# A change to a kernel

A Trainium2 kernel in raw Bass. Each change is traced through the code before it is run; then its result is given, and at the end why.

## The inputs

From the reference program:

~~~python
D_MODEL = 1024
BATCH = 1
SEQ = 256
DEPTH = 2
N_MIXERS = 2
N_MLSTM_LAYERS = (DEPTH + N_MIXERS - 1) // N_MIXERS
N_ATTN_LAYERS = DEPTH // N_MIXERS
MLSTM_HEADS = 4
MLSTM_QK_DIM = D_MODEL // (2 * MLSTM_HEADS)
MLSTM_V_DIM = D_MODEL // MLSTM_HEADS
MLSTM_CHUNK = 128
MLSTM_N_GATES = 4 * MLSTM_HEADS
MLSTM_IN_WIDTH = 2 * MLSTM_HEADS * MLSTM_QK_DIM + 2 * D_MODEL + MLSTM_N_GATES
FGATE_BIAS_LO = 3.0
FGATE_BIAS_HI = 6.0
ATTN_HEAD_DIM = 64
ATTN_Q_HEADS = D_MODEL // ATTN_HEAD_DIM
ATTN_KV_HEADS = 4
ATTN_GROUP = ATTN_Q_HEADS // ATTN_KV_HEADS
WINDOW = 128
ATTN_BLOCK = 128
ATTN_IN_WIDTH = (ATTN_Q_HEADS + 2 * ATTN_KV_HEADS) * ATTN_HEAD_DIM
ROPE_THETA = 10000.0
D_FF = -(-(8 * D_MODEL) // (3 * 256)) * 256
EPS = 1e-6
DEPTH_2 = 1
N_META = 16
BLOCK_Q = 128
RMS_EPS = 1e-6
MLA_HEADS = 16
MLA_Q_RANK = 256
MLA_KV_RANK = 128
MLA_NOPE_DIM = 64
MLA_ROPE_DIM = 32
MLA_V_DIM = 64
MLA_WIDTH = MLA_HEADS * MLA_V_DIM
FOX_HEADS = 16
FOX_HEAD_DIM = 64
def setup_inputs(seed=0):
    out = dict(first_inputs(seed))
    for name, value in second_inputs(seed + 1).items():
        if name != "x":
            out[name + "_2"] = value
    return out
def setup_inputs(seed=0):
    import zlib
    import numpy as np
    out = dict(_drawn_inputs(seed))
    spreads = {}
    factors = {'mlstm_norm_w': 3.129, 'attn_sink': 40.634, 'norm_ffn_w': 3.12}
    for name, (base, spread) in spreads.items():
        noise = np.random.default_rng([zlib.crc32(name.encode()), seed]).standard_normal(out[name].shape)
        drawn = base * np.exp(spread * noise) if base else spread * noise
        out[name] = __import__('jax').numpy.asarray(drawn.astype(out[name].dtype))
    for name, factor in factors.items():
        out[name] = (out[name] * factor).astype(out[name].dtype)
    return out
~~~

## The kernel

This version passes the check below. Parts that the changes do not touch are left out, as marked.

~~~python
from contextlib import ExitStack
import numpy as np
import concourse.bass as bass
from concourse import mybir
from concourse.alu_op_type import AluOpType as ALU
F32 = mybir.dt.float32
F32R = mybir.dt.float32r
I32 = mybir.dt.int32
ACT = mybir.ActivationFunctionType
AX = mybir.AxisListType.X
P = 128
R = 2
S = P * R
M = 16
L = M + S
D = 1024
KT = D // P
CH = 512
EPS = 1e-6
NEG = -1e30
H0, DK, DV = 4, 128, 256
VW = DV + 2
# ... lines 23 to 26 left out
C_MQ, C_MK, C_MV, C_MO, C_MOUT = 0, 1, 2, 4, 6
C_FFN = (8, 24)
C_AKV, C_AQ, C_AOUT = 19, 20, 22
C_C0, C_FK, C_FQ, C_FV, C_ZM, C_GA, C_BRM, C_ZF, C_GB, C_BRF, C_OUT = 35, 36, 38, 40, 42, 43, 46, 48, 49, 52, 54
N_CHUNKS = 56
STRIDE = {"zm": 2, "ga": 2, "zf": 2, "gb": 2}
# ... lines 33 to 36 left out
for _name, _n in (("norm_mix0", 8), ("norm_mix1", 8), ("norm_ffn0", 8), ("norm_ffn1", 8), ("mlstm_norm", 8),
                  ("pre_norm", 8), ("norm_final", 8), ("q_norm", 2), ("kv_norm", 1), ("b_gate", 4), ("fox_b", 1), ("inv_freq", 1),
                  ("sign", 1), ("sink", 16)):
    PC[_name] = _at
    _at += _n
N_PC = _at
L0_CONST = 2 * P + H0 * P
# ... lines 44 to 51 left out
RIDERS += token_major("fv", ts=(0, 1, 2)) + token_major("zm", (0,)) + token_major("ga", (0,))
RIDERS += token_major("zm", (1,)) + token_major("ga", (1,)) + token_major("brm") + token_major("zf", (0,)) + token_major("gb", (0,))
RIDERS += [[] for _ in range(2 * NH - len(RIDERS))]
MLA_TURNS = {RIDERS.index([("zm", j // 2, 1)]) + 1 + j % 2: (2 * j, 2 * j + 1) for j in range(4)}
TAIL_KEYS = [("zf", 1, r) for r in range(R)] + [("gb", 1, r) for r in range(R)] + [("brf", c, r) for c in range(2) for r in range(R)]
def acc_plan():
    keys = [("gates",)]
    keys += [("mq", b) for b in range(4)] + [("mk", b) for b in range(4)]
    keys += [(n, c, r) for n in ("mv", "mo", "mout") for c in range(2) for r in range(R)]
# ... lines 61 to 63 left out
    keys += [("aout", c, r) for c in range(2) for r in range(R)]
# ... lines 65 to 74 left out
    assert len(set(keys)) == len(keys)
    return {k: n for n, k in enumerate(keys)}
TAIL_TURNS = {0: (0, 1), 1: (2, 3), 3: (4, 5)}
USE = acc_plan()
AQ_RIDERS = (1, 4, 7, 10)
AOUT_SPLITS = (1, 4)
# ... lines 81 to 87 stand in the diff
for _j in range(2):
    LAST[("fv", _j, 2)] = C_FV + _j
del LAST[("brf", 1, 1)]
ZN = {k: i for i, k in enumerate([("zm", c, r) for c in range(2) for r in range(R)] + [("zf", c, r) for c in range(2) for r in range(R)])}
def z_count(i):
    return i + 1 + (4 if i >= 4 else 0)
ST = {}
_at = 0
for _name, _n in ST_TILES.items():
    ST[_name] = _at
# ... lines 98 to 100 left out
def two_blocks(nc, w_main, w_side, params, rows, c_l0, c_l1, c_b2, ident_d, x_d, meta_d, pos_d, out_d):
    ctx = ExitStack()
    with ctx:
        def sb(name, shape, dt=F32):
            return ctx.enter_context(nc.sbuf_tensor(name, shape, dt))
        def sem(name):
            return ctx.enter_context(nc.semaphore(name))
        bank = [ctx.enter_context(nc.psum_tensor(f"bank{i}", [P, 512], F32)) for i in range(8)]
# ... lines 109 to 112 left out
        w_raw = sb("w_raw", [P, 2, 4, CH])
        w_hi = sb("w_hi", [P, 2, KT, CH], F32R)
        w_lo = sb("w_lo", [P, 2, KT, CH], F32R)
# ... lines 116 to 123 left out
        ident = sb("ident", [P, P])
        par = sb("par", [P, N_PC])
        stat = sb("stat", [P, 32])
# ... lines 127 to 130 left out
        def ar(off, *shape):
            n = int(np.prod(shape))
            v = arena[:, off:off + n]
            names = "abcd"[:len(shape)]
            if len(shape) == 1:
                return v
            return v.rearrange(f"p ({' '.join(names)}) -> p {' '.join(names)}", **dict(zip(names[1:], shape[1:])))
# ... lines 138 to 145 left out
        XN = ar(4224, R, D)
        mqT, mkT, m_kn = ar(0, H0, S), ar(1024, H0, S), ar(2048, R, H0, DK)
        v_aug, o_gate = ar(6272, R, H0, VW), ar(8336, R, D)
        l0c = ar(10384, L0_CONST)
        m_mask = l0c[:, 0:2 * P].rearrange("p (a b) -> p a b", a=2)
        m_sel = l0c[:, 2 * P:].rearrange("p (a b) -> p a b", a=H0)
        g_rows = ar(11152, 4, S)
        row_a, row_b, row_c, row_m, row_n = (ar(12176 + 512 * i, 2, S) for i in range(5))
        row_i, row_e, row_w = ar(14736, 2, P), ar(14992, 2, S), ar(15504, 2, P)
        row_1 = ar(3072, 2, S)
        mcol = ar(15760, 40)
# ... lines 157 to 163 stand in the diff
        cosT, sinT, a_o = ar(14720, S), ar(14976, S), ar(6272, R, D)
        a_sw, a_tmp, ang = ar(8320, 2, S), ar(8832, 2, S), ar(9344, 3, S)
        pos_i = ar(11648, S).bitcast(I32)
        a_sm, a_pt = ar(10112, 2, R, S), ar(11136, 4, P)
        fkT, fqT, f_v, f_vm = ar(0, 8, L), ar(2176, 8, S), s_raw[:, :, :], ar(6272, D)
        kT, v_m, v_mm = ar(7296, NH, L), ar(11648, R, D), ar(13696, D)
        o_fox, y_mix = ar(7296, R, D), ar(9344, R, D)
        q_h, sm, pt = ar(14720, 2, S), ar(15232, 2, 416), ar(16064, 640)
        b2c, b2k = ar(16704, L + S), ar(15232, L + P)
        c_mask, q_tab, k_tab, k_sum = b2c[:, 0:L], b2c[:, L:], b2k[:, 0:L], b2k[:, L:]
        cn, cqn = ar(7296, 3, KC0), ar(7296 + 3 * KC0, 3, 384)
        hm, um, m_tmp = ar(11904, D), ar(12928, D), ar(3328, KT, M)
        sq = ar(11648, R, D)
        gain_u, scale_u, half_u = pcol("norm_mix0", 0, KT), small[:, 32:34], small[:, 34:36]
        kp, f_row = ar(2560, L), ar(2832, 4, L)
        o_mla = XN
# ... lines 180 to 182 left out
        row_g = ar(6272, D)
        w_landed = [sem("w_landed0"), sem("w_landed1")]
        w_hi_ok, w_lo_ok = sem("w_hi_ok"), sem("w_lo_ok")
        s_landed = [sem("s_landed0"), sem("s_landed1")]
        s_hi_ok, s_lo_ok, s_used = sem("s_hi_ok"), sem("s_lo_ok"), sem("s_used")
        acc_ready = [sem("acc_ready0"), sem("acc_ready1")]
        acc_free = [sem("acc_free0"), sem("acc_free1")]
        tp_ready, st_hi_ok, st_lo_ok = sem("tp_ready"), sem("st_hi_ok"), sem("st_lo_ok")
        xn_ready = sem("xn_ready")
        h_ready, h_half = sem("h_ready"), sem("h_half")
        av_ok = sem("av_ok")
        um_ok, um_ps, um_g, um_hi, um_lo, ru_ok, ru_ps, rrow_ok = (
            sem(n) for n in ("um_ok", "um_ps", "um_g", "um_hi", "um_lo", "ru_ok", "ru_ps", "rrow_ok"))
        hg_ok = sem("hg_ok")
        rs_ok, rb_ps = sem("rs_ok"), sem("rb_ps")
        ss_ok = sem("ss_ok")
        in_landed, meta_landed, c0_landed, c1_landed, c2_landed = (
            sem("in_landed"), sem("meta_landed"), sem("c0_landed"), sem("c1_landed"), sem("c2_landed"))
        pos_landed, rowg_landed = sem("pos_landed"), [sem("rowg_landed0"), sem("rowg_landed1")]
        silu_ok, g_tp, g_hi_ok, g_lo_ok = sem("silu_ok"), sem("g_tp"), sem("g_hi_ok"), sem("g_lo_ok")
        zero_ok = sem("zero_ok")
        out_landed = sem("out_landed")
        def landed(i):
            return 16 * (i + 1)
        block = ctx.enter_context(nc.Block())
        gr_ok, fa_ok, fe_ok, rows_ok, mc_ps, mc_ok = (sem(n) for n in ("gr_ok", "fa_ok", "fe_ok", "rows_ok", "mc_ps", "mc_ok"))
# ... lines 209 to 214 stand in the diff
        k_ok = sem("k_ok")
        f_ps, f1_ok, f2_ok, ncum_ok, kpe_ps, kp_ok, kr_ps = (
            sem(n) for n in ("f_ps", "f1_ok", "f2_ok", "ncum_ok", "kpe_ps", "kp_ok", "kr_ps"))
        th_ok, z_ok = sem("th_ok"), sem("z_ok")
        A1, A2, A3 = 0, NH, 2 * NH
        @block.sync
        def _(sp):
# ... lines 222 to 233 left out
            sp.dma_start(ident[:, :], ident_d).then_inc(in_landed, 16)
# ... lines 235 to 263 left out
            sp.dma_start(out_d.rearrange("(r p) d -> p r d", p=P), XN).then_inc(out_landed, 16)
            sp.wait_ge(out_landed, 16)
        @block.gpsimd
        def _(pool):
            pool.memset(stat[:, :], 1.0)
            pool.memset(zero_r.bitcast(F32), 0.0).then_inc(zero_ok, 1)
            pool.memset(row_1[0:H0, :, :], 1.0)
# ... lines 271 to 276 stand in the diff
            pool.dma_start(pos_i[:, :], pos_d.to_broadcast([P, S])).then_inc(pos_landed, 16)
            pool.wait_ge(h_ready, 3)
            pool.dma_start(b2c, c_b2[:, 0:L + S]).then_inc(c2_landed, 16)
            pool.dma_start(b2k, c_b2[:, L + S:]).then_inc(c2_landed, 16)
            pool.dma_start(row_g, rows[0]).then_inc(rowg_landed[0], 16)
# ... lines 282 to 284 left out
        def _(pe):
# ... lines 286 to 289 left out
            def acc_wait(key):
                n = USE[key]
                if n >= 2:
                    pe.wait_ge(acc_free[n % 2], n // 2)
                return acc[n % 2]
            def done(ins, key):
                ins.then_inc(acc_ready[USE[key] % 2], 1)
            def tok_cols(t):
                return slice(0, P) if t == 2 else slice(M + t * P, M + (t + 1) * P)
            def part_a(c, key, t, k0, k1, sh=x_hi, sl=x_lo, n0=0, n1=CH, moved=0):
                bank_ = acc_wait(key) if k0 == 0 else acc[USE[key] % 2]
                cols = tok_cols(t)
                if moved:
                    cols = slice(cols.start - moved, cols.stop - moved)
                for k in range(k0, k1):
                    if k % 4 == 0:
                        pe.wait_ge(w_lo_ok, 2 * c + k // 4 + 1)
                    ins = mm3(bank_[:, 0:n1 - n0], sh[:, k, cols], sl[:, k, cols],
                              w_hi[:, c % 2, k, n0:n1], w_lo[:, c % 2, k, n0:n1], k == 0, k == KT - 1)
                if k1 == KT:
                    done(ins, key)
            def part_b(c, key, b, t0, k0=0, k1=KT):
                bank_ = acc_wait(key) if k0 == 0 else acc[USE[key] % 2]
# ... lines 313 to 319 left out
            def evacuated(*keys):
                for key in keys:
                    pe.wait_ge(acc_free[USE[key] % 2], USE[key] // 2 + 1)
            def to_stationary(name, src, sem_, value, meta=None, ks=None):
                if sem_ is not None:
                    pe.wait_ge(sem_, value)
                for k in range(ST_TILES[name]) if ks is None else ks:
# ... lines 327 to 330 left out
                    if meta is not None:
                        pe.transpose(b[:, 0:M], meta(k), ident[0:M, 0:M])
                    for r in range(R):
                        ins = pe.transpose(b[:, M + r * P:M + (r + 1) * P], src(r, k), ident[:, :])
# ... lines 335 to 350 left out
            def xn(r, k):
                return XN[:, r, k * P:(k + 1) * P]
            pe.wait_ge(in_landed, 48)
            def gates_product(k):
                b = acc[USE[("gates",)] % 2]
# ... lines 356 to 363 left out
            def tiles_a(c, key, r, n0=0, n1=CH):
                return lambda k: part_a(c, key, r, k, k + 1, n0=n0, n1=n1)
            def tiles_b(c, key, b):
                return lambda k: part_b(c, key, b, M, k, k + 1)
            streamed("x0", xn, rows_ready(1), [gates_product, tiles_b(C_MQ, ("mq", 0), 0)])
            for b in range(1, 4):
                part_b(C_MQ, ("mq", b), b, M)
            for b in range(4):
                part_b(C_MK, ("mk", b), b, M)
# ... lines 373 to 386 stand in the diff
                    a = (d * R + r) * H0
                    pe.transpose(bank[5][:, a:a + H0], row_c[0:H0, d, r * P:(r + 1) * P], ident[0:H0, 0:H0])
                    pe.transpose(bank[5][:, 16 + a:16 + a + H0], row_e[0:H0, d, r * P:(r + 1) * P], ident[0:H0, 0:H0])
# ... lines 390 to 398 stand in the diff
                    pe.wait_ge(t_ok, hh)
                    pe.wait_ge(ei_ok, hh)
                pe.matmul(bank[3][:, :], m_sel[0:H0, hh, :], row_n[0:H0, :, :].rearrange("p a b -> p (a b)"),
                          start=True, stop=True).then_inc(bc_ps, 1)
# ... lines 403 to 414 stand in the diff
                    if n:
                        pe.wait_ge(c_ok, n)
# ... lines 417 to 436 stand in the diff
            def mixer_out(name, c, st, src, value, ffn_st, sem_):
                streamed(st, src, {0: lambda: pe.wait_ge(sem_, value)}, [tiles_a(c, (name, 0, r), r) for r in range(R)])
                part_a(c + 1, (name, 1, 0), 0, 0, KT)
                evacuated((name, 0, 1))
                to_stationary(ffn_st, residual_rows, None, 0, ks=range(2))
                part_a(c + 1, (name, 1, 1), 1, 0, KT)
            mixer_out("mout", C_MOUT, "m_out", xn, 2, "f0", xn_ready)
            def ffn(layer, mixer):
                name, c0, u0 = f"ffn{layer}", C_FFN[layer], U_DOWN[layer]
                n0 = USE[(name, 0, 0)]
                def up(f, j, transposes):
                    slot = (c0 + j) % 2
                    for r in range(R):
                        b_ = (n0 + r) % 2
                        pe.wait_ge(acc_free[b_], (n0 + r) // 2 + f)
# ... lines 452 to 460 left out
                def turn(f):
                    for r in range(R):
                        pe.wait_ge(acc_free[(n0 + r) % 2], (n0 + r) // 2 + f + 1)
                    for ks in range(2):
                        for r in range(R):
                            ins = pe.transpose(bank[2][:, ks * S + r * P:ks * S + (r + 1) * P],
                                               ffn_nat[:, 1, r, ks * P:(ks + 1) * P], ident[:, :])
                    ins.then_inc(g_tp, 1)
                def down(f, first=False, final=False):
                    pe.wait_ge(g_lo_ok, FB * layer + f + 1)
                    if final:
                        pe.wait_ge(s_lo_ok, u0 + 2 * f + 2)
                        for cc in range(2):
                            for ks in range(2):
                                slot = (u0 + ks) % 2
                                for r in range(R):
                                    ins = mm3(bank[4 + 2 * r + cc][:, :], ffh[:, ks, r * P:(r + 1) * P],
                                              ffl[:, ks, r * P:(r + 1) * P], s_hi[:, slot, cc * CH:(cc + 1) * CH],
                                              s_lo[:, slot, cc * CH:(cc + 1) * CH], False, ks == 1)
                            ins.then_inc(s_used, 1)
                        return
                    for ks in range(2):
                        slot = (u0 + ks) % 2
                        pe.wait_ge(s_lo_ok, u0 + 2 * f + ks + 1)
                        for r in range(R):
                            for cc in range(2):
                                ins = mm3(bank[4 + 2 * r + cc][:, :], ffh[:, ks, r * P:(r + 1) * P],
                                          ffl[:, ks, r * P:(r + 1) * P], s_hi[:, slot, cc * CH:(cc + 1) * CH],
                                          s_lo[:, slot, cc * CH:(cc + 1) * CH], False, False)
# ... lines 490 to 495 left out
                for k in range(KT):
                    if k == 0:
                        for r in range(R):
                            pe.wait_ge(acc_free[(n0 + r) % 2], (n0 + r) // 2)
# ... lines 500 to 638 left out
            def turn(n):
# ... lines 640 to 645 left out
                pe.transpose(bank[6][0:M, P:2 * P], s_[:, M + P:2 * M + P], ident[:, :]).then_inc(pt_ps, 1)
# ... lines 647 to 747 left out
        def _(act):
            def split_main(c, slot):
                for g in range(2):
                    act.wait_ge(w_landed[g], 16 * c + 16)
                    act.activation(w_hi[:, slot, 4 * g:4 * g + 4, :], w_raw[:, g, :, :], ACT.Copy).then_inc(w_hi_ok, 1)
            def split_side(u, after=None):
                act.wait_ge(s_landed[u % 2], 16 * (u // 2 + 1))
                if after is not None:
                    act.wait_ge(acc_ready[USE[after] % 2], USE[after] // 2 + 1)
                act.activation(s_hi[:, u % 2, :], s_raw[:, u % 2, :], ACT.Copy).then_inc(s_hi_ok, 1)
            def acc_in(key):
                n = USE[key]
                act.wait_ge(acc_ready[n % 2], n // 2 + 1)
                return acc[n % 2]
            def freed(ins, key):
                ins.then_inc(acc_free[USE[key] % 2], 1)
                if key in LAST and LAST[key] + 2 < N_CHUNKS:
                    split_main(LAST[key] + 2, LAST[key] % 2)
            def carry(out, key, width=CH, scale=1.0, rows=P):
                b = acc_in(key)
                freed(act.activation(out, b[0:rows, 0:width], ACT.Copy, scale=scale), key)
            def split_st(name, hi, scale=None, a=M, ks=None, after=None):
                for k in range(ST_TILES[name]) if ks is None else ks:
# ... lines 771 to 774 left out
                    sc = 1.0 if scale is None else scale(k)
                    act.activation(hi(k), tp_bank(n)[:, a:L], ACT.Copy, scale=sc).then_inc(st_hi_ok, 1)
            def sums(name, src, after, value, scratch=XN):
                act.wait_ge(after, value)
                for r in range(R):
                    ins = act.activation(scratch[:, r, :], src[:, r, :], ACT.Square, accum_out=stat[:, r:r + 1])
# ... lines 781 to 783 left out
            def split_both(name, scale, c, slot, first=0):
                for k in range(KT):
                    if k >= first:
                        split_st(name, x_tile(x_hi), scale, ks=(k,))
                    act.wait_ge(w_landed[k // 4], 16 * c + 16)
                    ins = act.activation(w_hi[:, slot, k, :], w_raw[:, k // 4, k % 4, :], ACT.Copy)
                    if k % 4 == 3:
                        ins.then_inc(w_hi_ok, 1)
            act.wait_ge(zero_ok, 1)
            sums("x0", h, in_landed, 48)
# ... lines 794 to 808 stand in the diff
            act.activation(row_b[0:H0, :, :], row_b[0:H0, :, :], ACT.Ln, bias=1.0).then_inc(fe_ok, 1)
            for b in range(4):
# ... lines 811 to 828 stand in the diff
                    act.wait_ge(qi_ok, hh)
                act.activation(m_ei[:, :, :], bank[2][:, 0:2 * P], ACT.Exp).then_inc(ei_ok, 1)
                act.wait_ge(t_ok, hh + 1)
                for d in range(2):
                    for r in range(R):
# ... lines 834 to 839 stand in the diff
                    if hh:
                        act.wait_ge(n_ps, 4 * hh)
                    act.activation(m_c[:, d, :], bank[5][:, 0:VW], ACT.Copy).then_inc(c_ok, 1)
# ... lines 843 to 850 stand in the diff
                    if r + hh:
                        act.drain()
                    ins = act.activation(m_sq, XN[:, r, hh * DV:(hh + 1) * DV], ACT.Square,
                                         accum_out=stat[:, 4 * r + hh:4 * r + hh + 1])
            ins.then_inc(ss_ok, 1)
            split_st("m_out", x_tile(x_hi), lambda k: pcol("mlstm_norm", k))
            def mixer_out(name, c, ffn_st, gain):
                acc_in((name, 0, 1))
                split_main(c + 2, c % 2)
                if name == "aout":
                    next_sides(0)
                scale = lambda k: pcol(gain, k)
                acc_in((name, 1, 1))
                split_both(ffn_st, scale, c + 3, (c + 1) % 2)
                sums(ffn_st, h, h_ready, 1 if ffn_st == "f0" else 3)
            mixer_out("mout", C_MOUT, "f0", "norm_ffn0")
            def ffn(layer, after):
                c0, u0, n0 = C_FFN[layer], U_DOWN[layer], USE[(f"ffn{layer}", 0, 0)]
                def gate(f):
                    for r in range(R):
                        act.wait_ge(acc_ready[(n0 + r) % 2], (n0 + r) // 2 + f + 1)
                        act.activation(ffn_nat[:, 0, r, :], acc[(n0 + r) % 2][:, 0:256], ACT.Silu,
                                       scale=stat[:, 24 + r:25 + r]).then_inc(silu_ok, 1)
                def turned(f):
                    act.wait_ge(g_tp, FB * layer + f + 1)
                    act.activation(ffh, bank[2][:, :], ACT.Copy).then_inc(g_hi_ok, 1)
                def block_(f, j, last=False):
                    turned(f - 1)
                    gate(f)
                    if not last:
                        split_main(c0 + f + 2, (c0 + j) % 2)
                    for s in range(2):
# ... lines 883 to 885 left out
                        act.activation(s_hi[:, slot, :], s_raw[:, slot, :], ACT.Copy).then_inc(s_hi_ok, 1)
                act.wait_ge(rs_ok, 1 + 2 * layer)
                gate(0)
                split_main(c0 + 2, c0 % 2)
# ... lines 890 to 900 left out
                split_main(c0 + FB + 1, (c0 + 2) % 2)
            def next_sides(layer):
                u = U_DOWN[layer] + 2 * FB
                act.wait_ge(s_used, u - 1)
                for s in range(2):
                    split_side(u + s)
            def swapped(i, key):
                b = acc_in(key)
                if i >= 2:
                    act.wait_ge(rot_ok, i - 1)
                for q in range(4):
                    ins = act.activation(a_sw[32 * (q ^ 1):32 * (q ^ 1) + 32, i % 2, :], b[32 * q:32 * q + 32, 0:S], ACT.Copy)
# ... lines 913 to 923 left out
            def split_half(c, slot, g):
                act.wait_ge(w_landed[g], 16 * c + 16)
                act.activation(w_hi[:, slot, 4 * g:4 * g + 4, :], w_raw[:, g, :, :], ACT.Copy).then_inc(w_hi_ok, 1)
            for b in range(4):
                if b == 2:
                    act.wait_ge(meta_landed, 16)
                    act.wait_ge(av_ok, 1)
                    act.activation(um[0:M, :], hm[0:M, :], ACT.Square, accum_out=stat[0:M, 0:1]).then_inc(ss_ok, 1)
# ... lines 932 to 942 left out
            for n in range(-1, NH):
# ... lines 944 to 946 left out
                if n == 3:
                    act.wait_ge(um_g, 1)
                    act.activation(x_hi[:, :, 0:M], m_tmp, ACT.Copy).then_inc(um_hi, 1)
# ... lines 950 to 954 left out
                if n >= 0:
# ... lines 956 to 958 left out
                    act.activation(a_pt[:, :, :], bank[5][:, :].rearrange("p (a b) -> p a b", a=4), ACT.Copy).then_inc(pt_ok, 1)
# ... lines 960 to 991 left out
            act.activation(kT[64:P, :, :], bank[6][64:P, 0:L].rearrange("p (a l) -> p a l", a=1).to_broadcast([64, NH, L]),
                           ACT.Copy).then_inc(k_ok, 1)
# ... lines 994 to 1006 left out
            def gate_in(key):
                b = acc_in(key)
                if key in ZN:
# ... lines 1010 to 1012 left out
                    act.activation(z_t[:, i % 2, :], b[:, :], ACT.Tanh,
                                   scale=half_u[:, key[2]:key[2] + 1]).then_inc(th_ok, 1)
# ... lines 1015 to 1018 left out
                freed(act.activation(out[:, key[2], key[1] * CH:(key[1] + 1) * CH], b[:, :], ACT.Tanh,
                                     scale=half_u[:, key[2]:key[2] + 1]), key)
# ... lines 1021 to 1042 left out
            def meta_turned(n):
                act.wait_ge(pt_ps, n + 1)
                act.wait_ge(o_ps, n)
                act.activation(pt[0:M, 384:640], bank[6][0:M, 0:2 * P], ACT.Copy).then_inc(ptm_ok, 1)
# ... lines 1047 to 1083 left out
        def _(dve):
            def rest_main(c, slot):
                for g in range(2):
                    dve.wait_ge(w_hi_ok, 2 * c + g + 1)
                    dve.tensor_tensor(w_lo[:, slot, 4 * g:4 * g + 4, :], w_raw[:, g, :, :],
                                      w_hi[:, slot, 4 * g:4 * g + 4, :], ALU.subtract).then_inc(w_lo_ok, 1)
            def rest_side(u):
                dve.wait_ge(s_hi_ok, u + 1)
                dve.tensor_tensor(s_lo[:, u % 2, :], s_raw[:, u % 2, :], s_hi[:, u % 2, :], ALU.subtract).then_inc(s_lo_ok, 1)
            def after_key(key):
                if key in LAST and LAST[key] + 2 < N_CHUNKS:
                    rest_main(LAST[key] + 2, LAST[key] % 2)
            def acc_in(key):
                n = USE[key]
                dve.wait_ge(acc_ready[n % 2], n // 2 + 1)
                return acc[n % 2]
            def rest_st(name, hi, lo, scale=None, a=M, ks=None):
                for k in range(ST_TILES[name]) if ks is None else ks:
# ... lines 1102 to 1104 left out
                    if scale is None:
                        ins = dve.tensor_tensor(lo(k), src, hi(k), ALU.subtract)
                    else:
                        ins = dve.scalar_tensor_tensor(out=lo(k), in0=src, scalar=scale(k), in1=hi(k),
                                                       op0=ALU.mult, op1=ALU.subtract)
                    ins.then_inc(st_lo_ok, 1)
            def rstd(name, parts, rows=P):
# ... lines 1112 to 1114 left out
                for w, width in parts:
                    dve.tensor_scalar(stat[0:rows, 8 + at:8 + at + w], stat[0:rows, at:at + w], 1.0 / width, EPS, ALU.mult, ALU.add)
                    at += w
                x, y, t = stat[0:rows, 8:8 + n], stat[0:rows, 16:16 + n], stat[0:rows, 0:n]
                dve.drain()
                dve.tensor_scalar(y.bitcast(I32), x.bitcast(I32), -0.5, float(0x5F3759DF), ALU.mult, ALU.add)
                dve.tensor_scalar(x, x, -0.5, None, ALU.mult)
                for step in range(3):
# ... lines 1123 to 1127 left out
                    dve.scalar_tensor_tensor(out=y if step < 2 else stat[0:rows, 24:24 + n], in0=t, scalar=1.5, in1=y,
                                             op0=ALU.add, op1=ALU.mult)
                dve.drain()
            def root_col(k):
                return stat[:, 24 + k:25 + k]
            def x_tile(t, a=M):
                return lambda k: t[:, k, a:L]
            def rest_both(name, scale, c, slot, first=0):
                for k in range(first, KT):
                    rest_st(name, x_tile(x_hi), x_tile(x_lo), scale, ks=(k,))
# ... lines 1138 to 1144 left out
            def scaled_rows(src):
                for r in range(R):
                    ins = dve.tensor_scalar(XN[:, r, :], src[:, r, :], root_col(r), None, ALU.mult)
                return ins
            dve.wait_ge(in_landed, 48)
            rstd("x0", [(R, D)])
            scaled_rows(h).then_inc(xn_ready, 1)
            rest_side(0)
# ... lines 1153 to 1159 stand in the diff
            dve.tensor_tensor(gr, gr, par[0:H0, PC["b_gate"]:PC["b_gate"] + 4].rearrange("p (a b) -> p a b", b=1)
                              .to_broadcast([H0, 4, S]), ALU.add)
            dve.drain()
            f2 = g_rows[0:H0, :, :].rearrange("p (d k) s -> p d k s", k=2)
# ... lines 1164 to 1169 stand in the diff
            dve.scalar_tensor_tensor(out=ra, in0=fg, scalar=0.0, in1=rb, op0=ALU.min, op1=ALU.subtract)
            dve.drain()
            dve.wait_ge(va_ok, 1)
            def tile(t, d, r):
                v = t[:, d, r * P:(r + 1) * P]
                return v if d == 0 else v[:, ::-1]
            ones = row_1[0:H0, :, :]
            for d in range(2):
                for r in range(R):
                    dve.tensor_tensor_scan(tile(rb, d, r), tile(ones, d, r), tile(ra, d, r), 0.0, ALU.mult, ALU.add)
# ... lines 1180 to 1186 left out
            for d in range(2):
                e = last[d]
                dve.tensor_tensor(small[0:H0, 40 + d:41 + d], rb[:, d, e:e + 1], rm[:, d, e:e + 1], ALU.add)
            dve.drain()
            for d in range(2):
                dve.tensor_tensor_scan(tile(rm, d, 1 - d), tile(rc, d, 1 - d), tile(rc, d, 1 - d), small[0:H0, 40 + d:41 + d],
                                       ALU.max, ALU.max)
            dve.drain()
            dve.tensor_scalar(rn, rm, -1.0, None, ALU.mult)
            dve.drain()
            dve.tensor_tensor(re_, rn, rb, ALU.subtract)
            for d in range(2):
                e = last[d]
# ... lines 1200 to 1217 stand in the diff
                                            m_mask[:, d, :].rearrange("p (a l) -> p a l", a=1).to_broadcast([P, R, P]), ALU.add)
# ... lines 1219 to 1241 stand in the diff
                        dve.tensor_scalar(t, b[:, DV:DV + 1], -1.0, None, ALU.mult)
                        dve.drain()
                        dve.scalar_tensor_tensor(out=small[:, 1:2], in0=b[:, DV:DV + 1], scalar=mcol[:, a:a + 1], in1=t,
                                                 op0=ALU.max, op1=ALU.max)
                        dve.drain()
                        if d == 0:
                            dve.reciprocal(small[:, 2:3], small[:, 1:2]).then_inc(rd_ok, 1)
                        else:
                            dve.reciprocal(small[:, 3:4], small[:, 1:2])
                            dve.wait_ge(hf_ok, 2 * hh + r + 1)
                            dve.drain()
# ... lines 1253 to 1259 stand in the diff
                    ins = dve.scalar_tensor_tensor(out=xs, in0=xs, scalar=root_col(4 * r + hh),
                                                   in1=o_gate[:, r, hh * DV:(hh + 1) * DV], op0=ALU.mult, op1=ALU.mult)
            ins.then_inc(xn_ready, 1)
            rest_st("m_out", x_tile(x_hi), x_tile(x_lo), lambda k: pcol("mlstm_norm", k))
            def mixer_out(name, ch, ffn_st, gain):
                for c in range(2):
                    for r in range(R):
                        key = (name, c, r)
                        b = acc_in(key)
                        hs = h[:, r, c * CH:(c + 1) * CH]
                        dve.tensor_tensor(hs, hs, b[:, :], ALU.add).then_inc(acc_free[USE[key] % 2], 1)
                        if (c, r) == (1, 1):
                            dve.drain().then_inc(h_ready, 1)
                        if (c, r) == (0, 1):
                            rest_main(ch + 2, ch % 2)
                            if name == "aout":
# ... lines 1276 to 1279 left out
            mixer_out("mout", C_MOUT, "f0", "norm_ffn0")
            def angles():
# ... lines 1282 to 1290 left out
                dve.tensor_scalar(ang[:, 1, :], ang[:, 0, :], 1.0 / TWO_PI, big, ALU.mult, ALU.add)
                dve.drain()
                dve.tensor_scalar(ang[:, 1, :], ang[:, 1, :], big, None, ALU.subtract)
                for cw in (c1, c2, c3):
                    dve.drain()
                    dve.scalar_tensor_tensor(out=ang[:, 0, :], in0=ang[:, 1, :], scalar=-cw, in1=ang[:, 0, :],
                                             op0=ALU.mult, op1=ALU.add)
                dve.drain()
                dve.tensor_scalar(ang[:, 1, :], ang[:, 0, :], float(np.pi / 2), None, ALU.add)
# ... lines 1300 to 1302 left out
                dve.tensor_tensor(ang[:, 1, :], ang[:, 1, :], ang[:, 2, :], ALU.add)
                dve.drain()
                dve.tensor_scalar(ang[:, 0:2, :], ang[:, 0:2, :], lim, -lim, ALU.min, ALU.max).then_inc(ang_ok, 1)
            def ffn(layer, after):
                c0, u0, n0 = C_FFN[layer], U_DOWN[layer], USE[(f"ffn{layer}", 0, 0)]
                def product(f):
                    for r in range(R):
                        b_ = (n0 + r) % 2
                        dve.wait_ge(silu_ok, 2 * FB * layer + 2 * f + r + 1)
                        dve.scalar_tensor_tensor(out=ffn_nat[:, 1, r, :], in0=acc[b_][:, 256:512], scalar=root_col(r),
                                                 in1=ffn_nat[:, 0, r, :], op0=ALU.mult, op1=ALU.mult).then_inc(acc_free[b_], 1)
# ... lines 1314 to 1349 left out
            def rotated(i, key, out):
                n = USE[key]
                dve.wait_ge(sw_ok, i + 1)
                dve.tensor_tensor(a_tmp[:, i % 2, :], acc[n % 2][:, 0:S], cosT, ALU.mult).then_inc(acc_free[n % 2], 1)
                dve.tensor_tensor(a_sw[:, i % 2, :], a_sw[:, i % 2, :], sinT, ALU.mult)
                dve.drain()
                dve.tensor_tensor(out, a_tmp[:, i % 2, :], a_sw[:, i % 2, :], ALU.add).then_inc(rot_ok, 1)
                after_key(key)
            def x1():
# ... lines 1359 to 1368 left out
                for r in range(R):
                    n = USE[("av", r)]
                    dve.wait_ge(acc_free[n % 2], n // 2 + 1)
# ... lines 1372 to 1378 left out
            for b in range(4):
                rotated(2 + b, ("aq", b), aqT[:, b, :])
                if b == 2:
                    rstd("meta", [(1, D)], rows=M)
                    dve.tensor_scalar(um[0:M, :], hm[0:M, :], stat[0:M, 24:25], None, ALU.mult).then_inc(um_ok, 1)
# ... lines 1384 to 1435 left out
            def u_():
                rest_st("u", x_tile(x_hi), x_tile(x_lo), lambda k: gain_u[:, k:k + 1], ks=range(4))
                dve.wait_ge(rowg_landed[0], 16)
                for r in range(R):
                    dve.tensor_tensor(XN[:, r, :], h[:, r, :], row_g, ALU.mult).then_inc(hg_ok, 1)
# ... lines 1441 to 1463 left out
            def keys_scaled(b):
                bk = acc_in(("fk", b))
                dve.tensor_tensor(fkT[:, b, :], bk[:, 0:L], r_row, ALU.mult).then_inc(acc_free[USE[("fk", b)] % 2], 1)
                if b >= FK_EARLY:
                    after_key(("fk", b))
            def queries_scaled(b):
                bk = acc_in(("fq", b))
                dve.scalar_tensor_tensor(out=fqT[:, b, :], in0=bk[:, 0:S], scalar=HD ** -0.5, in1=r_row[:, M:L],
                                         op0=ALU.mult, op1=ALU.mult).then_inc(acc_free[USE[("fq", b)] % 2], 1)
# ... lines 1473 to 1499 left out
            for p in range(8):
                if USE[("uk", p)] % 2 == 1:
                    b = acc_in(("uk", p))
                    dve.tensor_copy(kT[0:64, 2 * p, :], b[0:64, 0:L])
                    dve.tensor_copy(kT[0:64, 2 * p + 1, :], b[64:P, 0:L]).then_inc(acc_free[USE[("uk", p)] % 2], 1)
# ... lines 1505 to 1507 left out
            def query(n):
# ... lines 1509 to 1511 left out
                dve.tensor_tensor(q_h[:, n % 2, :], b[:, 0:S], q_tab, ALU.mult).then_inc(acc_free[USE[("uq", n)] % 2], 1)
            def gate(key):
# ... lines 1514 to 1517 left out
                if key in ZN:
# ... lines 1519 to 1522 left out
                    dve.scalar_tensor_tensor(out=t, in0=t, scalar=1.0, in1=z[:, :], op0=ALU.add,
                                             op1=ALU.mult).then_inc(acc_free[USE[key] % 2], 1)
# ... lines 1525 to 1531 left out
                dve.wait_ge(acc_free[USE[gate_key] % 2], USE[gate_key] // 2 + 1)
                ins = dve.scalar_tensor_tensor(out=g, in0=g, scalar=1.0, in1=b[:, :], op0=ALU.add, op1=ALU.mult)
                ins.then_inc(acc_free[USE[key] % 2], 1)
                if key[0] == "brm":
                    dve.drain().then_inc(z_ok, 1)
                else:
                    dve.drain()
                    dve.tensor_tensor(y, y, g, ALU.add).then_inc(z_ok, 1)
# ... lines 1540 to 1587 left out
            for r in range(R):
# ... lines 1589 to 1591 left out
                dve.tensor_tensor(XN[:, r, :], XN[:, r, :], h[:, r, :], ALU.add).then_inc(z_ok, 1)
def k_tiles(w):
    return w.reshape(-1, P, w.shape[1]).transpose(1, 0, 2)
def main_chunks(i):
# ... lines 1596 to 1618 left out
    cq, ckv, kpe, zm, fq, fk, fv, fl, zf, ga, gb = seg
# ... lines 1620 to 1702 left out
~~~

## The check

Each version is built for the chip and then run in the instruction-level simulator with its race detector on. The run must end, and the outputs must be finite and agree with the reference within bounds. A version can fail by a data race, a semaphore race, a deadlock, NaN or inf, wrong values, a read of memory that it has not written, or a refusal by the build. The simulator fills memory that was never written with NaN and refuses most reads of bytes that still belong to an earlier tile.

## Change 1, to the kernel above

~~~diff
--- before.py
+++ after.py
@@ -81,7 +81,7 @@
 ST_TILES = {"x0": 8, "m_out": 8, "f0": 8, "x1": 8, "a_out": 8, "f1": 8, "u": 8, "cqkv": 3, "o_mla": 8, "o_fox": 8, "mixed": 8}
 LAST = {("mq", 3): C_MQ, ("mk", 3): C_MK,
         ("fk", 3): C_FK, ("fk", 7): C_FK + 1, ("fq", 3): C_FQ, ("fq", 7): C_FQ + 1}
-for _name, _c in (("mv", C_MV), ("mo", C_MO), ("mout", C_MOUT), ("aout", C_AOUT), ("zm", C_ZM), ("brm", C_BRM),
+for _name, _c in (("mv", C_MV), ("mout", C_MOUT), ("aout", C_AOUT), ("zm", C_ZM), ("brm", C_BRM),
                   ("ga", C_GA), ("zf", C_ZF), ("brf", C_BRF), ("gb", C_GB), ("out", C_OUT)):
     for _j in range(2):
         LAST[(_name, _j, 1)] = _c + _j * STRIDE.get(_name, 1)
@@ -157,7 +157,7 @@
         m_t = ar(15800, 2, R, P)
         m_sd = ar(16312, 2, R, P)
         m_qi = ar(16824, 2, P)
-        m_kw = ar(3328, P)
+        m_kw = ar(3328, 2, P)
         m_ei, m_sq = ar(3072, 2, P), ar(15800, DV)
         m_c = ar(3584, 2, VW)
         aqT, akT, a_v, a_mask = ar(0, 8, S), ar(2048, 2, S), ar(2560, R, S), ar(14208, R, S)
@@ -209,6 +209,8 @@
         kn_ps, kn_ok, bc_ps, t_ok, in_ps, ei_ok = (sem(n) for n in ("kn_ps", "kn_ok", "bc_ps", "t_ok", "in_ps", "ei_ok"))
         s0_ps, wt_ok, sd_ok, kw_ok, c_ps, c_ok, qi_ok = (sem(n) for n in ("s0_ps", "wt_ok", "sd_ok", "kw_ok", "c_ps", "c_ok", "qi_ok"))
         n_ps, rd_ok, hf_ok, n_done, hs_ok, va_ok = (sem(n) for n in ("n_ps", "rd_ok", "hf_ok", "n_done", "hs_ok", "va_ok"))
+        og1_ok = sem("og1_ok")
+        n_bank = (bank[6], bank[7], bank[4], bank[6])
         ang_ok, tab_ok, sw_ok, rot_ok = (sem(n) for n in ("ang_ok", "tab_ok", "sw_ok", "rot_ok"))
         sc_ps, nm_ok, p_ok, pt_ps, pt_ok, ptm_ok, o_ps, o_ok = (
             sem(n) for n in ("sc_ps", "nm_ok", "p_ok", "pt_ps", "pt_ok", "ptm_ok", "o_ps", "o_ok"))
@@ -271,6 +273,24 @@
             pool.memset(v_aug[:, :, :, DV:DV + 1], 1.0)
             pool.memset(v_aug[:, :, :, DV + 1:VW], 0.0).then_inc(va_ok, 1)
             pool.dma_start(l0c, c_l0).then_inc(c0_landed, 16)
+            pool.wait_ge(mc_ok, 1)
+            pool.wait_ge(kn_ok, 2)
+            for hh in range(H0):
+                for d in range(2):
+                    if hh:
+                        pool.wait_ge(c_ps, 2 * hh + d - 1)
+                    a = 32 + d * H0 + hh
+                    pool.tensor_scalar(m_kw[:, d, :], m_kn[:, d, hh, :], mcol[:, a:a + 1], None, ALU.mult).then_inc(kw_ok, 1)
+                if hh:
+                    pool.wait_ge(n_ps, 4 * hh)
+                pool.wait_ge(ei_ok, hh + 1)
+                for d in range(2):
+                    ins = pool.tensor_tensor(m_qi[:, d, :], mqT[:, hh, (1 - d) * P:(2 - d) * P], m_ei[:, d, :], ALU.mult)
+                ins.then_inc(qi_ok, 1)
+                n = USE[("mo", hh // 2, hh % 2)]
+                pool.wait_ge(acc_free[n % 2], n // 2 + 1)
+                og = o_gate[:, hh % 2, hh // 2 * CH:(hh // 2 + 1) * CH]
+                pool.tensor_scalar(og, og, 1.0, None, ALU.add).then_inc(og1_ok, 1)
             pool.wait_ge(h_ready, 1)
             pool.dma_start(hm[0:M, :], meta_d).then_inc(meta_landed, 16)
             pool.dma_start(a_mask, c_l1.rearrange("p (r s) -> p r s", r=R)).then_inc(c1_landed, 16)
@@ -373,14 +393,14 @@
             for c in range(2):
                 for r in range(R):
                     part_a(C_MV + c, ("mv", c, r), r, 0, KT)
-            for r in range(R):
-                if r == 0:
-                    evacuated(("mk", 2), ("mk", 3))
-                if r:
-                    pe.wait_ge(kn_ok, 1)
-                for hh in range(H0):
-                    ins = pe.transpose(bank[4][:, hh * P:(hh + 1) * P], mkT[:, hh, r * P:(r + 1) * P], ident[:, :])
-                ins.then_inc(kn_ps, 1)
+                    if c == 0:
+                        if r == 0:
+                            evacuated(("mk", 2), ("mk", 3))
+                        else:
+                            pe.wait_ge(kn_ok, 1)
+                        for hh in range(H0):
+                            ins = pe.transpose(bank[4][:, hh * P:(hh + 1) * P], mkT[:, hh, r * P:(r + 1) * P], ident[:, :])
+                        ins.then_inc(kn_ps, 1)
             pe.wait_ge(rows_ok, 1)
             for d in range(2):
                 for r in range(R):
@@ -390,9 +410,6 @@
             for d in range(2):
                 ins = pe.transpose(bank[5][:, 32 + d * H0:32 + (d + 1) * H0], row_w[0:H0, d, :], ident[0:H0, 0:H0])
             ins.then_inc(mc_ps, 1)
-            for c in range(2):
-                for r in range(R):
-                    part_a(C_MO + c, ("mo", c, r), r, 0, KT)
             pe.wait_ge(c0_landed, 16)
             for hh in range(H0):
                 if hh:
@@ -403,12 +420,14 @@
                 pe.matmul(bank[2][:, 0:2 * P], m_sel[0:H0, hh, :], row_i[0:H0, :, :].rearrange("p a b -> p (a b)"),
                           start=True, stop=True).then_inc(in_ps, 1)
                 if hh:
-                    pe.wait_ge(sd_ok, hh)
-                pe.wait_ge(kn_ok, 2)
+                    pe.wait_ge(hf_ok, 2 * hh)
+                else:
+                    pe.wait_ge(kn_ok, 2)
                 for r in range(R):
                     ins = pe.matmul(bank[4][:, r * P:(r + 1) * P], mkT[:, hh, r * P:(r + 1) * P],
                                     mqT[:, hh, r * P:(r + 1) * P], start=True, stop=True)
                 ins.then_inc(s0_ps, 1)
+                part_a(C_MO + hh // 2, ("mo", hh // 2, hh % 2), hh % 2, 0, KT)
                 for d in range(2):
                     n = 2 * hh + d
                     pe.wait_ge(kw_ok, n + 1)
@@ -417,20 +436,21 @@
                     else:
                         pe.wait_ge(va_ok, 1)
                         evacuated(("mv", 1, 0), ("mv", 1, 1))
-                    pe.matmul(bank[5][:, 0:VW], m_kw[:, :], v_aug[:, d, hh, :], start=True, stop=True).then_inc(c_ps, 1)
+                    pe.matmul(bank[5][:, 0:VW], m_kw[:, d, :], v_aug[:, d, hh, :], start=True, stop=True).then_inc(c_ps, 1)
                 pe.wait_ge(sd_ok, hh + 1)
                 for r in range(R):
                     for d in range(2):
-                        n = 4 * hh + 2 * r + d
-                        if n >= 2:
-                            pe.wait_ge(n_done if d else hf_ok, n // 2)
+                        if (r, d) == (1, 1):
+                            pe.wait_ge(hf_ok, 2 * hh + 1)
+                        elif r == 0 and hh:
+                            pe.wait_ge(n_done, 2 * hh - d)
+                        b = n_bank[2 * r + d]
                         second = (r == 1 - d)
-                        ins = pe.matmul(bank[6 + n % 2][:, 0:VW], m_sd[:, d, r, :], v_aug[:, r, hh, :], start=True,
-                                        stop=not second)
+                        ins = pe.matmul(b[:, 0:VW], m_sd[:, d, r, :], v_aug[:, r, hh, :], start=True, stop=not second)
                         if second:
                             pe.wait_ge(c_ok, 2 * hh + d + 1)
                             pe.wait_ge(qi_ok, hh + 1)
-                            ins = pe.matmul(bank[6 + n % 2][:, 0:VW], m_qi[:, d, :], m_c[:, d, :], start=False, stop=True)
+                            ins = pe.matmul(b[:, 0:VW], m_qi[:, d, :], m_c[:, d, :], start=False, stop=True)
                         ins.then_inc(n_ps, 1)
             def residual_rows(r, k):
                 return h[:, r, k * P:(k + 1) * P]
@@ -794,15 +814,16 @@
             split_side(0)
             split_main(0, 0)
             split_st("x0", x_tile(x_hi), lambda k: pcol("norm_mix0", k))
-            split_main(1, 1)
-            split_side(1)
             b = acc_in(("gates",))
             for g in range(4):
                 ins = act.activation(g_rows[0:H0, g, :], b[32 * g:32 * g + H0, 0:S], ACT.Copy)
             freed(ins, ("gates",))
+            carry(mqT[:, 0, :], ("mq", 0), S, DK ** -0.5)
+            split_main(1, 1)
+            for b in range(1, 4):
+                carry(mqT[:, b, :], ("mq", b), S, DK ** -0.5)
+            split_side(1)
             split_side(2, after=("gates",))
-            for b in range(4):
-                carry(mqT[:, b, :], ("mq", b), S, DK ** -0.5)
             act.wait_ge(fa_ok, 1)
             act.activation(row_b[0:H0, :, :], row_a[0:H0, :, :], ACT.Exp, scale=-1.0)
             act.drain()
@@ -811,18 +832,15 @@
                 carry(mkT[:, b, :], ("mk", b), S)
             for c in range(2):
                 for r in range(R):
-                    carry(v_aug[:, r, 2 * c:2 * c + 2, 0:DV], ("mv", c, r))
-            for r in range(R):
-                act.wait_ge(kn_ps, r + 1)
-                act.activation(m_kn[:, r, :, :], bank[4][:, :].rearrange("p (a b) -> p a b", a=H0), ACT.Copy).then_inc(kn_ok, 1)
+                    if c == 0:
+                        carry(v_aug[:, r, 0:2, 0:DV], ("mv", c, r))
+                        act.wait_ge(kn_ps, r + 1)
+                        act.activation(m_kn[:, r, :, :], bank[4][:, :].rearrange("p (a b) -> p a b", a=H0), ACT.Copy).then_inc(kn_ok, 1)
+                    else:
+                        carry(v_aug[:, r, 2 * c:2 * c + 2, 0:DV], ("mv", c, r))
             act.wait_ge(mc_ps, 1)
             act.activation(mcol[:, 0:16], bank[5][:, 0:16], ACT.Copy)
             act.activation(mcol[:, 16:40], bank[5][:, 16:40], ACT.Exp).then_inc(mc_ok, 1)
-            for c in range(2):
-                for r in range(R):
-                    key = ("mo", c, r)
-                    b = acc_in(key)
-                    freed(act.activation(o_gate[:, r, c * CH:(c + 1) * CH], b[:, :], ACT.Sigmoid), key)
             for hh in range(H0):
                 act.wait_ge(in_ps, hh + 1)
                 if hh:
@@ -834,6 +852,9 @@
                         a = (d * R + r) * H0 + hh
                         ins = act.activation(m_t[:, d, r, :], m_t[:, d, r, :], ACT.Exp, bias=mcol[:, a:a + 1])
                 ins.then_inc(wt_ok, 1)
+                key = ("mo", hh // 2, hh % 2)
+                b = acc_in(key)
+                freed(act.activation(o_gate[:, hh % 2, hh // 2 * CH:(hh // 2 + 1) * CH], b[:, :], ACT.Tanh, scale=0.5), key)
                 for d in range(2):
                     n = 2 * hh + d
                     act.wait_ge(c_ps, n + 1)
@@ -843,8 +864,10 @@
                 for r in range(R):
                     n = 4 * hh + 2 * r
                     act.wait_ge(rd_ok, 2 * hh + r + 1)
-                    act.activation(XN[:, r, hh * DV:(hh + 1) * DV], bank[6 + n % 2][:, 0:DV], ACT.Copy,
+                    act.activation(XN[:, r, hh * DV:(hh + 1) * DV], n_bank[2 * r][:, 0:DV], ACT.Copy,
                                    scale=small[:, 2:3]).then_inc(hf_ok, 1)
+                if hh % 2:
+                    split_main(C_MO + 2 + hh // 2, hh // 2)
             act.wait_ge(n_done, 8)
             for r in range(R):
                 for hh in range(H0):
@@ -1153,7 +1176,6 @@
             rest_main(0, 0)
             rest_st("x0", x_tile(x_hi), x_tile(x_lo), lambda k: pcol("norm_mix0", k))
             rest_main(1, 1)
-            rest_side(1)
             n = USE[("gates",)]
             dve.wait_ge(acc_free[n % 2], n // 2 + 1)
             gr = g_rows[0:H0, :, :]
@@ -1164,6 +1186,7 @@
             ig, fg = f2[:, :, 0, :], f2[:, :, 1, :]
             ra, rb, rc, rm, rn, re_ = (t[0:H0, :, :] for t in (row_a, row_b, row_c, row_m, row_n, row_e))
             dve.scalar_tensor_tensor(out=ra, in0=fg, scalar=-1.0, in1=fg, op0=ALU.mult, op1=ALU.max).then_inc(fa_ok, 1)
+            rest_side(1)
             rest_side(2)
             dve.wait_ge(fe_ok, 1)
             dve.drain()
@@ -1200,18 +1223,11 @@
                 dve.tensor_scalar(row_i[0:H0, d, :], rn[:, d, (1 - d) * P:(2 - d) * P], small[0:H0, 40 + d:41 + d], None, ALU.add)
                 ins = dve.tensor_scalar(row_w[0:H0, d, :], rc[:, d, d * P:(d + 1) * P], rn[:, d, e:e + 1], None, ALU.add)
             ins.then_inc(rows_ok, 1)
-            for c in range(2, 8):
+            for c in range(2, C_MO + 2):
                 rest_main(c, c % 2)
             dve.wait_ge(c0_landed, 16)
             dve.wait_ge(mc_ok, 1)
-            dve.wait_ge(kn_ok, 2)
             for hh in range(H0):
-                def state_keys(d):
-                    n = 2 * hh + d
-                    if n:
-                        dve.wait_ge(c_ps, n)
-                    a = 32 + d * H0 + hh
-                    dve.tensor_scalar(m_kw, m_kn[:, d, hh, :], mcol[:, a:a + 1], None, ALU.mult).then_inc(kw_ok, 1)
                 dve.wait_ge(bc_ps, hh + 1)
                 for d in range(2):
                     ins = dve.tensor_tensor(m_t[:, d, :, :], bank[3][:, d * S:(d + 1) * S].rearrange("p (r l) -> p r l", r=R),
@@ -1219,23 +1235,17 @@
                 ins.then_inc(t_ok, 1)
                 if hh:
                     dve.wait_ge(n_ps, 4 * hh)
-                dve.wait_ge(ei_ok, hh + 1)
-                for d in range(2):
-                    ins = dve.tensor_tensor(m_qi[:, d, :], mqT[:, hh, (1 - d) * P:(2 - d) * P], m_ei[:, d, :], ALU.mult)
-                ins.then_inc(qi_ok, 1)
-                state_keys(0)
                 dve.wait_ge(wt_ok, hh + 1)
                 dve.wait_ge(s0_ps, hh + 1)
                 for d in range(2):
                     ins = dve.tensor_tensor(m_sd[:, d, :, :], m_t[:, d, :, :], bank[4][:, 0:S].rearrange("p (r l) -> p r l", r=R),
                                             ALU.mult)
                 ins.then_inc(sd_ok, 1)
-                state_keys(1)
                 dve.drain()
                 for r in range(R):
                     for d in range(2):
                         n = 4 * hh + 2 * r + d
-                        b = bank[6 + n % 2]
+                        b = n_bank[2 * r + d]
                         dve.wait_ge(n_ps, n + 1)
                         t = small[:, 0:1]
                         a = 16 + (d * R + r) * H0 + hh
@@ -1253,7 +1263,12 @@
                             xs = XN[:, r, hh * DV:(hh + 1) * DV]
                             dve.scalar_tensor_tensor(out=xs, in0=b[:, 0:DV], scalar=small[:, 3:4], in1=xs,
                                                      op0=ALU.mult, op1=ALU.add).then_inc(n_done, 1)
+                if hh % 2:
+                    rest_main(C_MO + 2 + hh // 2, hh // 2)
             rstd("hs", [(8, DV)])
+            dve.tensor_scalar(stat[:, 24:32], stat[:, 24:32], 0.5, None, ALU.mult)
+            dve.drain()
+            dve.wait_ge(og1_ok, H0)
             for r in range(R):
                 for hh in range(H0):
                     xs = XN[:, r, hh * DV:(hh + 1) * DV]
~~~

### Trace

1. Hunks in order.
 - `LAST` drops "mo".
 - `m_kw` becomes two halves at `ar(3328, 2, P)`.
 - New `og1_ok` and `n_bank = (6, 7, 4, 6)`.
 - Pool gains a loop writing `m_kw`, `m_qi` and `o_gate + 1`.
 - PE puts the kn transposes (bank 4) inside the mv loop, puts one "mo" product in each head, and changes the waits before the bank 4, 6 and 7 matmuls.
 - ACT reorders the start (`split_main(1, 1)`, `split_side(1)`, mq), interleaves kn copies with mv, replaces Sigmoid by Tanh(0.5x) per head, and splits chunks 6 and 7 at hh = 1 and 3.
 - DVE delays `rest_side(1)`, stops the early rests at chunk 5, loses `state_keys` and the `m_qi` products, follows `n_bank`, rests chunks 6 and 7 in the loop, and halves `stat[:, 24:32]`.

2. Arena. `m_ei` is 3072..3327, `m_kw` 3328..3583, and `m_c` starts at 3584, so the larger `m_kw` fits exactly. `row_1` (3072..3583) overlaps `m_ei` and `m_kw`. Its readers are the DVE scans, before `rows_ok`. Pool writes `m_kw` after `mc_ok`, which follows `mc_ps` and PE's `rows_ok` wait. ACT writes `m_ei` after `in_ps`, also behind `rows_ok`. No live overlap.

3. Chunks. Do chunks 4 to 7 still get both halves?
 - `("mv", 0, 1)` has LAST 2 and splits 4; `("mv", 1, 1)` has LAST 3 and splits 5.
 - DVE rests `range(2, 6)`, so 2 to 5.
 - ACT's `split_main(C_MO + 2 + hh // 2, hh // 2)` gives 6 into slot 0 at hh = 1 and 7 into slot 1 at hh = 3; DVE matches both.
 - Chunk 4 is read by mo(0,0) and mo(0,1), and ACT's `acc_in` of mo(0,1) precedes the overwrite. Chunk 5 is the same with mo(1,1).
 - `w_hi_ok` and `w_lo_ok` keep chunk order, so the counts hold.

4. Start of ACT. mq(0) is carried before `split_main(1, 1)`. Of the main chunks PE needs only chunk 0, with the x0 tiles, for gates and mq(0), and DVE rests both before it waits for chunk 1. No cycle.
 `split_side(1)` now follows gates. Could gates need side 1? A side tile holds 1024 columns and the gates output spans 128 partitions over 8 k tiles, 1024 columns in all. `split_side(2, after=("gates",))` also ties slot 0 alone to gates. Side 0 suffices on this evidence; the body of `gates_product` is left out.
 DVE's `fa_ok` needs gates and, through `rest_main(1, 1)` ahead of it, ACT's `split_main(1, 1)`, which ACT issues before its `fa_ok` wait; `rest_side(1)` comes after it, so ACT's `fa_ok` wait after both side splits is met. The SP load order is left out; a side 3 load ahead of chunk 2 there would matter, but nothing printed shows it.

5. kn transposes. r = 0 waits on mk(2), mk(3). mk(3)'s carry also splits chunk 3, whose landing presumably needs `rest_main(2)`, after DVE's rows. Those need `fe_ok`, given before the mk carries. r = 1: PE waits `kn_ok` 1, and ACT gives it after mv(0,0) and `kn_ps` 1. ACT then carries mv(0,1), which PE finished before that wait, and takes `kn_ps` 2. The orders agree. Bank 4 is not rewritten before `kn_ok` 2 in head 0.

6. Pool, `m_kw`. hh = 0: waits `mc_ok`, `kn_ok` 2, writes both halves. hh = 1: d = 0 waits `c_ps` 1, d = 1 waits `c_ps` 2. hh = 3: 5 and 6. Half 0's last reader is C product 2(hh-1), count 2hh-1; half 1's has count 2hh. Both match. C product 0 writes bank 5 after `kw_ok` 1, hence after `mc_ok`, so ACT has read the columns.

7. Pool, `m_qi`. `n_ps` 4hh covers the readers of the previous head, `ei_ok` hh+1 covers the producer, and ACT rewrites `m_ei` only after `qi_ok` hh. All operands are SBUF; the Trainium skill's GPSIMD page forbids PSUM to this engine. It also warns that consecutive Pool instructions do not order different cores; here no Pool result is read by a later Pool instruction from other partitions.

8. Gates. USE order is mo(0,0), (0,1), (1,0), (1,1), and head hh runs mo(hh//2, hh%2) on all engines. Pool waits `acc_free` n//2+1, ACT's increment after Tanh, then adds 1. For the last key, the next increment on that counter is DVE's mout, after `og1_ok` 4, so no other increment stands in. For mo(1,0) too the next increment on its counter is DVE's mout, after `og1_ok` 4; for mo(0,0) and mo(0,1) ACT's increments are in order. DVE waits `og1_ok` 4 before reading `o_gate`. Value: 0.5(1 + tanh(x/2)) is sigmoid(x), with the 0.5 in all eight root columns, between drains.

9. PSUM banks, head hh. Products go (0,0) to bank 6, (0,1) to 7, (1,0) to 4, (1,1) to 6.
 - Bank 4: S0 read by DVE is closed by `sd_ok` hh+1 before (1,0). The next S0 waits `hf_ok` 2hh (2 at hh = 1, 6 at hh = 3), the ACT read of r = 1, itself behind `rd_ok`, so DVE's column reads are done.
 - Bank 6: (1,1) waits `hf_ok` 2hh+1, the ACT read of (0,0). The next (0,0) waits `n_done` 2hh, after DVE's read of (1,1).
 - Bank 7: the next (0,1) waits `n_done` 2hh-1, DVE's read for r = 0 of the last head.
 - ACT and DVE together: r = 0 uses 6 against 7, r = 1 uses 4 against 6. DVE's d = 0 reads end before `rd_ok` lets ACT in. No same-bank pair.

10. Removed waits. DVE's `kn_ok`, `ei_ok` and `c_ps` waits went with operands it no longer touches. `m_sd` is still rewritten after `n_ps` 4hh. `small[:, 2:3]` is protected by DVE's `hf_ok` wait in d = 1. PE's old `sd_ok` hh wait is implied by the full `sd_ok` hh wait already made in the previous head.

11. Cycle test, head 0. PE: bc, in, S0, mo, then `kw_ok` 1. Pool gives `kw_ok` 1 and 2 before waiting on `ei_ok`. ACT: exp, weights, Tanh, then C copies. PE: C 0, C 1 after `c_ok` 1, then `sd_ok`, (0,0), and (0,1) with `c_ok` 2 and `qi_ok` 1. (1,1) waits `hf_ok` 1, which ACT gives after `rd_ok` 1, fed by `n_ps` 1. Head 1: `kw_ok` 3 needs Pool past mo(0,0)'s gate, already freed. At its end ACT waits for chunk 6, whose staging was freed by `rest_main(5)` before the loop. Head 3's chunk 7 needs DVE's `rest_main(6)`, which depends on ACT's split of 6 and not on later heads. No cycle.

12. Leaving the loop. Every x_hi reader of "mo" is done before ACT's `split_st("m_out")`. `m_sq` overlaps `m_t`, and `n_done` 8 precedes it. Pool's later DMAs follow `h_ready`, after its loop.

13. Forecast: no fault is found in printed lines. The riskiest new access is the (1,0) product into bank 4 and the next head's S0 over it, closed by `sd_ok` hh+1 and `pe.wait_ge(hf_ok, 2 * hh)`. What remains open is the unprinted SP load order against the later `rest_side(1)`, which would show as a hang. A pass is expected.

Verdict before the run: it passes the check (chance of passing: 84 in 100).

### Result

The version passed the check.

## Why change 1 passed

A near version failed with a data race:

~~~text
PsumBankConflict: PSUM bank conflict (core 0): PE WRITE(bank4) and the earlier Activation READ(bank4) both use PSUM bank 4, partitions 0-31, and nothing orders them: the earlier instruction is Activation instruction #41 and engine PE is only synchronized with Activation instructions through #38.
Prior Instruction I-5029 : ACT Activation wait:S[kn_ps]>=2 out=[dt.float32@arena_set+2560:[[17232, 128], [1, 512]]] in=[dt.float32@bank4_set:[[512, 128], [1, 512]], 0, 1, 0] func=ActivationFunctionType.Copy  update:S[kn_ok]++1
[cut]
~~~

From that version to this one:

~~~diff
--- before.py
+++ after.py
@@ -210,5 +210,5 @@
         s0_ps, wt_ok, sd_ok, kw_ok, c_ps, c_ok, qi_ok = (sem(n) for n in ("s0_ps", "wt_ok", "sd_ok", "kw_ok", "c_ps", "c_ok", "qi_ok"))
         n_ps, rd_ok, hf_ok, n_done, hs_ok, va_ok = (sem(n) for n in ("n_ps", "rd_ok", "hf_ok", "n_done", "hs_ok", "va_ok"))
-        og_ok, og1_ok = sem("og_ok"), sem("og1_ok")
+        og1_ok = sem("og1_ok")
         n_bank = (bank[6], bank[7], bank[4], bank[6])
         ang_ok, tab_ok, sw_ok, rot_ok = (sem(n) for n in ("ang_ok", "tab_ok", "sw_ok", "rot_ok"))
@@ -288,5 +288,6 @@
                     ins = pool.tensor_tensor(m_qi[:, d, :], mqT[:, hh, (1 - d) * P:(2 - d) * P], m_ei[:, d, :], ALU.mult)
                 ins.then_inc(qi_ok, 1)
-                pool.wait_ge(og_ok, hh + 1)
+                n = USE[("mo", hh // 2, hh % 2)]
+                pool.wait_ge(acc_free[n % 2], n // 2 + 1)
                 og = o_gate[:, hh % 2, hh // 2 * CH:(hh // 2 + 1) * CH]
                 pool.tensor_scalar(og, og, 1.0, None, ALU.add).then_inc(og1_ok, 1)
@@ -421,10 +422,10 @@
                 if hh:
                     pe.wait_ge(hf_ok, 2 * hh)
+                else:
+                    pe.wait_ge(kn_ok, 2)
                 for r in range(R):
                     ins = pe.matmul(bank[4][:, r * P:(r + 1) * P], mkT[:, hh, r * P:(r + 1) * P],
                                     mqT[:, hh, r * P:(r + 1) * P], start=True, stop=True)
                 ins.then_inc(s0_ps, 1)
-                if hh >= 2:
-                    pe.wait_ge(og_ok, hh - 1)
                 part_a(C_MO + hh // 2, ("mo", hh // 2, hh % 2), hh % 2, 0, KT)
                 for d in range(2):
@@ -854,5 +855,5 @@
                 key = ("mo", hh // 2, hh % 2)
                 b = acc_in(key)
-                act.activation(o_gate[:, hh % 2, hh // 2 * CH:(hh // 2 + 1) * CH], b[:, :], ACT.Tanh, scale=0.5).then_inc(og_ok, 1)
+                freed(act.activation(o_gate[:, hh % 2, hh // 2 * CH:(hh // 2 + 1) * CH], b[:, :], ACT.Tanh, scale=0.5), key)
                 for d in range(2):
                     n = 2 * hh + d
~~~

Bank 4 is where the new order could most easily have broken. ACT's second copy into `m_kn` reads all 512 columns of bank 4 after `kn_ps` 2, and head 0's S0 product then writes columns 0 to 255 of it. The passing version keeps `else: pe.wait_ge(kn_ok, 2)` before that product.

The near version lacked that branch. Its message names an Activation read with `wait:S[kn_ps]>=2` and `update:S[kn_ok]++1`, which is this second copy, ACT #41. PE was synchronized only through #38. PE's earlier `kn_ok` wait was for 1, and the buffer wait of `("mv", 1, 1)` covers only the carry of `("mv", 0, 1)`, which ACT issues before that copy. The cut message does not show the PE instruction; the S0 product of head 0 is the likely one.

The kernel before the change had `pe.wait_ge(kn_ok, 2)` ahead of every S0. For later heads `pe.wait_ge(hf_ok, 2 * hh)` covers ACT's read of product (1,0).

The rule comes from the message and the Trainium skill's PSUM page: two engines on the same bank and quadrant must be ordered.

The trace in hindsight. The forecast was right. Step 5 decided it: "Bank 4 is not rewritten before `kn_ok` 2 in head 0", though it did not quote the `else` branch, and step 13 named the `hf_ok` wait instead as the riskiest place's closure. Step 9 covers the later heads: `hf_ok` 2 at hh = 1 and 6 at hh = 3 recount correctly.

Steps 4 and 5 leaned on left-out lines: the use of side 0 alone in `gates_product`, and the SP load order. The pass settles the doubt that the later `rest_side(1)` would hang in the simulator; a chip was not run.

To carry over. When PSUM products are moved between transposes and a bank gains a new user, check for the first loop trip separately that the writer waits for the last copy's count, here `kn_ok` 2 and not 1, because the later trips' wait does not exist yet.
